# A change to a kernel

A Trainium2 kernel in Tile. Each change is traced through the code before it is run; then its result is given, and at the end why.

## The inputs

From the reference program:

~~~python
D_MODEL = 2048
BATCH = 1
SEQ = 512
DEPTH = 1
D_MIX = D_MODEL
D_RNN = D_MIX // 2
RNN_BLOCKS = 16
RNN_BLOCK = D_RNN // RNN_BLOCKS
CONV_WIDTH = 4
LRU_C = 8.0
MLA_HEADS = 8
QK_NOPE = 128
QK_ROPE = 64
V_HEAD = 128
D_ATT = MLA_HEADS * V_HEAD
Q_LORA = 512
KV_LORA = 512
ROPE_THETA = 10000.0
Q_BLOCK = 128
EPS = 1e-6
IN_SPLITS = (D_RNN, D_RNN, Q_LORA, KV_LORA, QK_ROPE, D_ATT)
D_IN = D_RNN + D_RNN + Q_LORA + KV_LORA + QK_ROPE + D_ATT
ADA_SCALE = 0.5
kernel_name = "hymba_rglru_mla_adaln_layer"
_drawn_inputs = setup_inputs
def setup_inputs(seed: int = 0) -> dict:
    key = jax.random.key(seed)
    ks = jax.random.split(key, 24)
    f32 = jnp.float32
    nrm = lambda k, shape, s: jax.random.normal(k, shape, f32) * s
    gain = lambda k, n: 1.0 + 0.02 * jax.random.normal(k, (DEPTH, n), f32)
    x = jax.random.normal(ks[0], (BATCH, SEQ, D_MODEL), f32)
    c = jax.random.normal(ks[1], (BATCH, D_MODEL), f32)
    offsets = jax.random.randint(ks[2], (BATCH, 1), 0, 1024, dtype=jnp.int32)
    positions = offsets + jnp.arange(SEQ, dtype=jnp.int32)[None, :]
    u = jax.random.uniform(ks[3], (DEPTH, D_RNN), f32, 0.9, 0.999)
    sl = u ** (1.0 / LRU_C)
    lru_lambda = jnp.log(sl) - jnp.log1p(-sl)
    return {
        "x": x,
        "c": c,
        "positions": positions,
        "w_ada": nrm(ks[4], (DEPTH, D_MODEL, 3 * D_MODEL), ADA_SCALE * D_MODEL ** -0.5),
        "b_ada": nrm(ks[5], (DEPTH, 3 * D_MODEL), 0.01),
        "w_in": nrm(ks[6], (DEPTH, D_MODEL, D_IN), D_MODEL ** -0.5),
        "conv_w": nrm(ks[7], (DEPTH, CONV_WIDTH, D_RNN), CONV_WIDTH ** -0.5),
        "conv_b": nrm(ks[8], (DEPTH, D_RNN), 0.01),
        "w_rg_a": nrm(ks[9], (DEPTH, RNN_BLOCKS, RNN_BLOCK, RNN_BLOCK), RNN_BLOCK ** -0.5),
        "b_rg_a": nrm(ks[10], (DEPTH, D_RNN), 0.01),
        "w_rg_x": nrm(ks[11], (DEPTH, RNN_BLOCKS, RNN_BLOCK, RNN_BLOCK), RNN_BLOCK ** -0.5),
        "b_rg_x": nrm(ks[12], (DEPTH, D_RNN), 0.01),
        "lru_lambda": lru_lambda,
        "q_a_norm": gain(ks[13], Q_LORA),
        "w_uq": nrm(ks[14], (DEPTH, Q_LORA, MLA_HEADS * (QK_NOPE + QK_ROPE)), Q_LORA ** -0.5),
        "kv_a_norm": gain(ks[15], KV_LORA),
        "w_ukv": nrm(ks[16], (DEPTH, KV_LORA, MLA_HEADS * (QK_NOPE + V_HEAD)), KV_LORA ** -0.5),
        "q_norm_nope": gain(ks[17], QK_NOPE),
        "q_norm_rope": gain(ks[18], QK_ROPE),
        "k_norm_nope": gain(ks[19], QK_NOPE),
        "k_norm_rope": gain(ks[20], QK_ROPE),
        "w_out": nrm(ks[21], (DEPTH, D_MIX, D_MODEL), D_MIX ** -0.5),
    }
def setup_inputs(seed=0):
    import zlib
    import numpy as np
    out = dict(_drawn_inputs(seed))
    spreads = {}
    factors = {'b_ada': 5.21,
     'conv_b': 8.0,
     'b_rg_a': 200.0,
     'b_rg_x': 64.0,
     'q_a_norm': 8.0,
     'w_uq': 3.6,
     'kv_a_norm': 8.0,
     'q_norm_nope': 8.0,
     'q_norm_rope': 8.0,
     'k_norm_nope': 8.0,
     'k_norm_rope': 8.0}
    for name, (base, spread) in spreads.items():
        noise = np.random.default_rng([zlib.crc32(name.encode()), seed]).standard_normal(out[name].shape)
        drawn = base * np.exp(spread * noise) if base else spread * noise
        out[name] = __import__('jax').numpy.asarray(drawn.astype(out[name].dtype))
    for name, factor in factors.items():
        out[name] = (out[name] * factor).astype(out[name].dtype)
    return out
~~~

## The kernel

This version passes the check below. Parts that the changes do not touch are left out, as marked.

~~~python
import itertools
import math
from contextlib import ExitStack, nullcontext
import numpy as np
import concourse.bass as bass
import concourse.bacc as bacc
import concourse.tile as tile
from concourse import mybir
from concourse.bass_utils import run_bass_kernel_spmd
F32 = mybir.dt.float32
F32R = mybir.dt.float32r
BF16 = mybir.dt.bfloat16
I32 = mybir.dt.int32
AF = mybir.ActivationFunctionType
ALU = mybir.AluOpType
AX = mybir.AxisListType
P = 128
S = 512
D = 2048
NK = D // P
NT = S // P
CHUNKS = ((0, 2), (2, 3), (5, 4), (9, 7))
EPS = 1e-6
MLA_H = 8
WIDE = (3, 2, 2)
NARROW = (3, 3, 3)
NPRE = 1
NPOST = 2
NF = 8
GROUP = (4, 2, 2, 1)
MORDER = tuple(range(8)) + tuple(range(20, 24)) + tuple(range(16, 20)) + tuple(range(8, 16)) + tuple(range(24, 32))
TK = (7, 10, 10, 10, 10)
GSTART = 22
NB0 = 0
NB1 = 1
P0 = 8
XA = 4
SETUP = (1, 2)
NACC = 6
GAHEAD = 5
GRATE = 1.7
BANKS = dict(u=(0, 1), f=(2,), sc=(4, 5), tp=(6,), op=(6,), tq=(7,), oa=(2, 3, 0, 1, 7, 4, 5, 6))
QUOTA = (13, 6, 5, 6, 10)
MAGIC = 12582912.0
C_BADA, C_CW, C_CB, C_BA, C_BX, C_LAM, C_QA, C_KVA, NVEC = 0, 48, 80, 88, 96, 104, 112, 116, 120
R_QN, R_KN, R_QR, R_KR, R_IF, R_ID, R_MK, NROW = 0, 128, 256, 320, 384, 416, 544, 672
TWO_PI = 2.0 * math.pi
def _cut(v, q):
    return round(v / q) * q
P1C = _cut(TWO_PI, 2.0 ** -9)
P2C = _cut(TWO_PI - P1C, 2.0 ** -21)
P3C = TWO_PI - P1C - P2C
def _mod2pi(v):
    return v - round(v / TWO_PI) * TWO_PI
C20, C8 = _mod2pi(2.0 ** 20), _mod2pi(256.0)
C20H, C8H = _cut(C20, 2.0 ** -9), _cut(C8, 2.0 ** -9)
INV_FREQ = np.array([
# ... lines 58 to 66 left out
def body(ctx, nc, tc, a):
    V, G, A, PE, DMA = nc.vector, nc.gpsimd, nc.scalar, nc.tensor, nc.sync
    last_tab = [None]
    def act(out, in_, func, **kw):
        return A.activation(out=out, in_=in_, func=func, **kw)
    def tab(out, in_, func, **kw):
        if last_tab[0] is None:
            i = act(out, in_, func, **kw)
        else:
            with tc.issue_after(last_tab[0]):
                i = act(out, in_, func, **kw)
        last_tab[0] = i.ins if hasattr(i, "ins") else i
        return i
    def stt(out, in0, scalar, in1, op0, op1, **kw):
        return V.scalar_tensor_tensor(out=out, in0=in0, scalar=scalar, in1=in1, op0=op0, op1=op1, **kw)
    mark = [None]
    def behind():
        return tc.issue_after(mark[0]) if mark[0] is not None else nullcontext()
    def ins_of(i):
        return i.ins if hasattr(i, "ins") else i
    def ts(o, i, s1, s2, o0, o1=None):
        if s2 is None:
            return V.tensor_scalar(out=o, in0=i, scalar1=s1, scalar2=None, op0=o0)
        return V.tensor_scalar(out=o, in0=i, scalar1=s1, scalar2=s2, op0=o0, op1=o1)
    def tt(o, x, y, op):
        return V.tensor_tensor(out=o, in0=x, in1=y, op=op)
    def split(hi, lo, src):
        act(hi, src, AF.Copy)
        tt(lo, src, hi.bitcast(F32), ALU.subtract)
    def mm(out, lhsT, rhs, start, stop, **kw):
        PE.matmul(out=out, lhsT=lhsT, rhs=rhs, start=start, stop=stop, **kw)
    def mm3(out, wh, wl, xh, xl, start, stop, **kw):
        mm(out, wh, xh, start, False, **kw)
        mm(out, wh, xl, False, False, **kw)
        mm(out, wl, xh, False, stop, **kw)
    def cols(i):
        return slice(i * P, (i + 1) * P)
    def mm_hi(out, wh, c0, xs, start):
        for i, (xh, xl) in enumerate(xs):
            mm(out, wh[:, cols(c0 + i)], xh, start and i == 0, False)
            mm(out, wh[:, cols(c0 + i)], xl, False, False)
    def mm_lo(out, wl, c0, xs, stop):
        for i, (xh, _) in enumerate(xs):
            mm(out, wl[:, cols(c0 + i)], xh, False, stop and i == len(xs) - 1)
    def mm3s(out, wh, wl, xs, start, stop):
        mm_hi(out, wh, 0, xs, start)
        mm_lo(out, wl, 0, xs, stop)
    def run(gen):
        for _ in gen:
            pass
    ctx.enter_context(tc.manual_schedule(engines={mybir.EngineType.SP}))
    cst = ctx.enter_context(tc.tile_pool(name="cst", bufs=1))
    pj = ctx.enter_context(tc.tile_pool(name="pj", bufs=1))
    big = ctx.enter_context(tc.tile_pool(name="big", bufs=1))
    psp = ctx.enter_context(tc.tile_pool(name="psp", bufs=1, space=bass.MemoryType.PSUM))
    wctx = ExitStack()
    WT = ("wraw", "whi", "wlo")
    wpool = [[wctx.enter_context(tc.tile_pool(name=t, bufs=1)) for t in WT], 2 * S, WIDE]
    p1ctx = ExitStack()
    p1 = p1ctx.enter_context(tc.tile_pool(name="p1", bufs=1))
    cyc = {}
    def banks(**kinds):
        for kind, lst in kinds.items():
            cyc[kind] = itertools.cycle(lst)
    def bank(kind, name):
        return psp.tile([P, S], F32, tag=f"b{next(cyc[kind])}", name=name)
    banks(mm=(0, 1, 2, 3, 4, 5), aux=(6, 7))
    def pjt(n, dt=F32, name=None):
        return pj.tile([P, S], dt, tag=f"pj{n}", name=name or f"pj{n}")
    def bigt(n, name, dt=F32):
        return big.tile([P, 2, S], dt, tag=f"B{n}", name=name)
    raws = itertools.cycle((None, None, None, 16, 17))
    def wtile(tag, name, dt=F32R):
        pools, n, bufs = wpool
        i = WT.index(tag)
        return pools[i].tile([P, n], dt, tag=tag, name=name, bufs=bufs[i])
    def wraw():
        n = next(raws) if wpool[1] > S and extra_raw[0] else None
        return wtile("wraw", "wraw", F32) if n is None else bigt(n, "wraw").rearrange("p k s -> p (k s)")
    extra_raw = [True]
    def wload(src, n):
        raw = wraw()
        DMA.dma_start(out=raw[:, :n], in_=src)
        hi, lo = wtile("whi", "whi"), wtile("wlo", "wlo")
        split(hi[:, :n], lo[:, :n], raw[:, :n])
        return hi, lo
    NB = 18
    vec = cst.tile([P, NVEC], F32, name="vec")
    row = cst.tile([P, NROW], F32, name="row")
    pos_i = p1.tile([P, NT], I32, name="pos_i")
    ident = row[:, R_ID:R_ID + P]
    ident_b = cst.tile([P, P], BF16, name="ident_b")
    mask_b = cst.tile([P, P], BF16, name="mask_b")
    ones = cst.tile([P, P], F32, name="ones")
    mhalf = cst.tile([P, 8], F32, name="mhalf")
    mod = cst.tile([P, 48], F32, name="mod")
    modh = cst.tile([P, 48], F32, name="modh")
    rl = cst.tile([P, 2, 2, NT], F32, name="rl")
    qtab = cst.tile([P, 2, NT, 64], F32, name="qtab")
    ktab = pjt(33, F32, "ktab").rearrange("p (f i c) -> p f i c", f=2, i=NT)
    sp8 = cst.tile([P, 8], F32, name="sp8")
    nsp8 = cst.tile([P, 8], F32, name="nsp8")
    kst_h = cst.tile([P, S], F32R, name="kst_h")
    kst_l = cst.tile([P, S], F32R, name="kst_l")
    crow = bigt(15, "crow")
    crow2 = bigt(14, "crow2")
    for i, t in enumerate((crow, crow2)):
        DMA.dma_start(out=t[0:1], in_=a["c"][:, i * 1024:(i + 1) * 1024])
    V.memset(ones, 1.0)
    G.memset(mhalf, -0.5)
    def rsq(out, ss, scale, n):
        G.tensor_scalar(out=out, in0=ss, scalar1=scale, scalar2=EPS, op0=ALU.mult, op1=ALU.add)
        G.tensor_tensor(out=out, in0=out, in1=mhalf[:, :n], op=ALU.pow)
    cb = p1.tile([P, 4, S], F32, name="cb")
    for q in range(4):
        cb_ps = bank("mm", "cb_ps")
        mm(cb_ps, ones[0:1, :], (crow, crow2)[q // 2][0:1, q % 2], True, True)
        tab(cb[:, q], cb_ps, AF.Silu)
    xt = {}
    xn = [0]
    def xslot(name):
        n = xn[0]
        xn[0] += 1
        return pjt((36, 37, 34, 35)[n % 4], F32, name)
    def xload(k, keep=False):
        xt[k] = pjt(34 + k, F32, f"x{k}") if keep else xslot(f"x{k}")
        DMA.dma_start(out=xt[k], in_=a["x"][k])
    an = [0]
    ttr_last = [None]
    def ttr(t, cv, j, first, last):
        with behind():
            ttr_last[0] = V.tensor_tensor_reduce(
                out=t, in0=t, in1=cv, op0=ALU.mult, op1=ALU.add, scale=1.0,
                scalar=vec[:, C_BADA + j:C_BADA + j + 1] if first else modh[:, j:j + 1],
                accum_out=(mod if last else modh)[:, j:j + 1])
    def ada(j, parts=1):
        t = p1.tile([P, 4, S], F32, tag="ada", name="ada", bufs=3)
        w = 4 // parts
        for n in range(parts):
            c = slice(n * w, (n + 1) * w)
            DMA.dma_start(out=t[:, c], in_=a["ada"][j][:, n * w * S:(n + 1) * w * S].rearrange("p (k s) -> p k s", k=w))
            ttr(t[:, c], cb[:, c], j, n == 0, n == parts - 1)
            yield
    def ada_late(j, cbt, ring):
        for hf in range(2):
            t = bigt(ring[an[0] % len(ring)], "ada")
            an[0] += 1
            DMA.dma_start(out=t, in_=a["ada"][j][:, hf * 1024:(hf + 1) * 1024].rearrange("p (k s) -> p k s", k=2))
            ttr(t, cbt[hf], j, hf == 0, hf == 1)
            yield
    def setup_rope():
        rt = bigt(12, "rt").rearrange("p k s -> p (k s)")
        tmp = lambda nm: rt[:, "abcde".index(nm) * P:("abcde".index(nm) + 1) * P]
        posf = p1.tile([P, NT], F32, tag="posf", name="posf")
        V.tensor_copy(out=posf, in_=pos_i)
        ang, nn, n2, xx, kk = tmp("a"), tmp("b"), tmp("c"), tmp("d"), tmp("e")
        for i in range(NT):
            ts(ang[:, i * 32:(i + 1) * 32], row[:, R_IF:R_IF + 32], posf[:, i:i + 1], None, ALU.mult)
        def rnd(o, i, s):
            ts(o, i, s, MAGIC, ALU.mult, ALU.add)
            ts(o, o, -MAGIC, None, ALU.add)
        def fma(o, i, s, o2):
            stt(o, i, s, o2, ALU.mult, ALU.add)
        rnd(nn, ang, 1.0 / 256.0)
        fma(ang, nn, -256.0, ang)
        rnd(n2, nn, 1.0 / 4096.0)
        fma(nn, n2, -4096.0, nn)
        ts(xx, n2, C20H, None, ALU.mult)
        fma(xx, nn, C8H, xx)
        rnd(kk, xx, 1.0 / TWO_PI)
        for c in (P1C, P2C, P3C):
            fma(xx, kk, -c, xx)
        fma(xx, n2, C20 - C20H, xx)
        fma(xx, nn, C8 - C8H, xx)
        rnd(kk, ang, 1.0 / TWO_PI)
        for c in (P1C, P2C, P3C):
            fma(ang, kk, -c, ang)
        tt(xx, xx, ang, ALU.add)
        rnd(kk, xx, 1.0 / TWO_PI)
        for c in (P1C, P2C, P3C):
            fma(xx, kk, -c, xx)
        ts(xx, xx, 3.1415925, -3.1415925, ALU.min, ALU.max)
        sn, cs = nn, n2
        tab(sn, xx, AF.Sin)
        tab(cs, xx, AF.Sin, scale=0.5)
        tt(cs, cs, cs, ALU.mult)
        ts(cs, cs, -2.0, 1.0, ALU.mult, ALU.add)
        sm = (128 + 64) ** -0.5
        ts(row[:, R_QN:R_QN + P], row[:, R_QN:R_QN + P], sm, None, ALU.mult)
        ts(row[:, R_QR:R_QR + 64], row[:, R_QR:R_QR + 64], sm, None, ALU.mult)
        for t, g0 in ((qtab, R_QR), (ktab, R_KR)):
            for f, sc in enumerate((cs, sn)):
                for hf in range(2):
                    gv = row[:, g0 + 32 * hf:g0 + 32 * hf + 32].rearrange("p (o c) -> p o c", o=1)
                    tt(t[:, f, :, 32 * hf:32 * hf + 32], sc.rearrange("p (i c) -> p i c", i=NT),
                       gv.broadcast_to([P, NT, 32]), ALU.mult)
        V.tensor_copy(out=ident_b, in_=ident)
        V.tensor_copy(out=mask_b, in_=row[:, R_MK:R_MK + P])
    def setup_sp():
        lam = vec[:, C_LAM:C_LAM + 8]
        tmp = lambda nm: p1.tile([P, 8], F32, tag="sp" + nm, name="sp" + nm)
        ab, s, y, y2, acc, rc = (tmp(x) for x in "abcdef")
        act(ab, lam, AF.Abs)
        tab(s, ab, AF.Sigmoid, scale=-1.0)
        ts(rc, s, -1.0, 2.0, ALU.mult, ALU.add)
        V.reciprocal(out=rc, in_=rc)
        tt(y, s, rc, ALU.mult)
        tt(y2, y, y, ALU.mult)
        V.memset(acc, 1.0 / 17.0)
        for kx in range(7, -1, -1):
            tt(acc, acc, y2, ALU.mult)
            ts(acc, acc, 1.0 / (2 * kx + 1), None, ALU.add)
        tt(acc, acc, y, ALU.mult)
        ts(rc, lam, -1.0, 0.0, ALU.mult, ALU.max)
        ts(rc, rc, 8.0, None, ALU.mult)
        stt(sp8, acc, 16.0, rc, ALU.mult, ALU.add)
        ts(nsp8, sp8, -1.0, None, ALU.mult)
    ss8 = p1.tile([P, 8], F32, name="ss8")
    sqj = bigt(13, "sqj").rearrange("p k s -> p (k s)")
    def xsq(i):
        for j in range(2):
            t = bigt(2 + 2 * i + j, "xtok").rearrange("p k s -> p (k s)")
            DMA.dma_start(out=t, in_=a["xtok"][i][:, j * 1024:(j + 1) * 1024])
            act(sqj, t, AF.Square, accum_out=ss8[:, j * 4 + i:j * 4 + i + 1])
            if j == 0:
                for k in range(KT0):
                    PE.transpose(xps[k][:, i * P:(i + 1) * P], t[:, k * P:(k + 1) * P], ident)
    hh, hl = {}, {}
    ada0 = [ada(16, 2), ada(0, 2)]
    KT0 = CHUNKS[0][1]
    DMA.dma_start(out=ident, in_=a["row"][:, R_ID:R_ID + P])
    xps = [bank("aux", "xps") for k in range(KT0)]
    for i in range(NT + 1):
        if i == XA:
            DMA.dma_start(out=vec, in_=a["vec"])
            ts(vec[:, 16:32], vec[:, 16:32], 1.0, None, ALU.add)
            run(ada0[0])
        if i < NT:
            xsq(i)
    for k in range(KT0):
        xt[k] = pjt(34 + k, F32, f"x{k}")
        V.tensor_copy(out=xt[k], in_=xps[k])
    rx = p1.tile([P, NT], F32, name="rx")
    G.tensor_tensor(out=rx, in0=ss8[:, 0:4], in1=ss8[:, 4:8], op=ALU.add)
    rsq(rx, rx, 1.0 / D, NT)
    rb_ps = bank("aux", "rb_ps")
    for i in range(NT):
        mm(rb_ps[:, i * P:(i + 1) * P], rx[:, i:i + 1].broadcast_to([P, P]), ident, True, True)
    rb = p1.tile([P, S], F32, tag="rb", name="rb")
    act(rb, rb_ps, AF.Copy)
    def make_h(k):
        if k >= CHUNKS[0][1]:
            xload(k)
            G.tensor_tensor(out=xt[k], in0=xt[k], in1=rb, op=ALU.mult)
        parts = 2 if k < KT0 else 1
        if k:
            yield from ada(16 + k, parts)
        yield from ada0[1] if k == 0 else ada(k, parts)
        x = xt[k]
        t = bigt(k, f"h{k}", F32R)
        hh[k], hl[k] = t[:, 0], t[:, 1]
        if k < CHUNKS[0][1]:
            stt(x, x, mod[:, 16 + k:17 + k], rb, ALU.mult, ALU.mult)
            ts(hh[k], x, mod[:, k:k + 1], None, ALU.add)
            i = stt(hl[k], x, mod[:, k:k + 1], hh[k].bitcast(F32), ALU.add, ALU.subtract)
            mark[0] = ins_of(i)
        else:
            act(hh[k], x, AF.Identity, scale=mod[:, 16 + k:17 + k], bias=mod[:, k:k + 1])
            act(x, x, AF.Identity, scale=mod[:, 16 + k:17 + k], bias=mod[:, k:k + 1])
            tt(hl[k], x, hh[k].bitcast(F32), ALU.subtract)
    run(make_h(0))
    NG = NF // 4
    wfs = {(k, n): bigt(6 + k * NG + n, "wfs", F32R) for k in range(KT0) for n in range(NG)}
    wfraw = {kn: pjt(16 + i, F32, "wfraw") for i, kn in enumerate(wfs)}
    def wf_load(k, n):
        raw = wfraw[k, n]
        DMA.dma_start(out=raw, in_=a["winf"][k, n])
        act(wfs[k, n][:, 0], raw, AF.Copy)
    def wf_lo(k, n):
        tt(wfs[k, n][:, 1], wfraw[k, n], wfs[k, n][:, 0].bitcast(F32), ALU.subtract)
    for n in range(NG):
        wf_load(0, n)
    los = iter(range(NG))
    for i, _ in enumerate(make_h(1)):
        if i >= NB0:
            with tc.issue_after(ins_of(ttr_last[0])):
                for n in itertools.islice(los, NB1):
                    wf_lo(0, n)
    for n in los:
        with behind():
            wf_lo(0, n)
    for n in range(NG):
        wf_load(1, n)
        with behind():
            wf_lo(1, n)
    DMA.dma_start(out=row[:, :R_ID], in_=a["row"][:, :R_ID])
    DMA.dma_start(out=row[:, R_MK:], in_=a["row"][:, R_MK:])
    DMA.dma_start(out=pos_i, in_=a["pos"])
    XR, GR, QC, KVC, GA, KR = 0, 8, 16, 20, 24, 32
    slot = {m: pjt(m) for m in range(33)}
    NCH = len(CHUNKS)
    def evac(ci, m, ps):
        if ci == 0:
            act(slot[m], ps, AF.Copy)
        else:
            tt(slot[m], ps, slot[m], ALU.add)
    def hs(ci):
        k0, kc = CHUNKS[ci]
        return [(hh[k], hl[k]) for k in range(k0, k0 + kc)]
    def proj_group(ci, g):
        kc, G = CHUNKS[ci][1], GROUP[ci]
        ms = MORDER[g * G:(g + 1) * G]
        wh, wl = wload(a[f"win{ci}"][g], G * kc * P)
        ps = [bank("mm", "pp") for _ in ms]
        for i in range(G):
            mm_hi(ps[i], wh, i * kc, hs(ci), True)
        for i, m in enumerate(ms):
            mm_lo(ps[i], wl, i * kc, hs(ci), True)
            evac(ci, m, ps[i])
    def proj_last(n, kind, parts):
        ps = bank(kind, "pp")
        kc = CHUNKS[LC][1]
        for k0, k1 in parts:
            wh, wl = wload(a[f"win{LC}"][n, :, k0 * P:k1 * P], (k1 - k0) * P)
            mm3s(ps, wh, wl, hs(LC)[k0:k1], k0 == 0, k1 == kc)
            if k1 == kc:
                evac(LC, MORDER[n], ps)
            yield
    def proj_first(ms):
        k0, kc = CHUNKS[0]
        ps = [bank("mm" if n < 6 else "aux", "pp") for n, m in enumerate(ms)]
        for k in range(k0, k0 + kc):
            for i, (w, h) in enumerate(((0, hh), (0, hl), (1, hh))):
                for n, m in enumerate(ms):
                    mm(ps[n], wfs[k, n // 4][:, w, (n % 4) * P:(n % 4 + 1) * P], h[k], k == k0 and i == 0, k == k0 + kc - 1 and i == 2)
        for n, m in enumerate(ms):
            evac(0, m, ps[n])
    def proj_kr(ci):
        k0, kc = CHUNKS[ci]
        ps = bank("mm", "pk")
        raw = wraw()
        DMA.dma_start(out=raw[:, :kc * 64], in_=a[f"wkr{ci}"])
        hl_ = wtile("whi", "wkhl")
        w3 = hl_[:, :kc * P].rearrange("p (k h c) -> p k h c", k=kc, h=2)
        r3 = raw[:, :kc * 64].rearrange("p (k c) -> p k c", k=kc)
        act(w3[:, :, 0], r3, AF.Copy)
        tt(w3[:, :, 1], r3, w3[:, :, 0].bitcast(F32), ALU.subtract)
        for i, (h, l) in enumerate(hs(ci)):
            mm(ps, hl_[:, cols(i)], h, i == 0, False)
            mm(ps, hl_[:, cols(i)], l, False, i == kc - 1)
        evac(ci, KR, ps)
    LC = NCH - 1
    for ci in range(LC):
        nk0, nkc = CHUNKS[ci + 1]
        hgen = itertools.chain.from_iterable(make_h(k) for k in range(nk0, nk0 + nkc))
        done = 0
        ng = 32 // GROUP[ci]
        g0 = NF // GROUP[ci] if ci == 0 else 0
        if ci == 0:
            proj_first(MORDER[:NF])
        for g in range(g0, ng):
            while done < 2 * nkc * (g + 1 - g0) // (ng - 1 - g0):
                next(hgen, None)
                done += 1
            if g == (g0 + ng) // 2:
                proj_kr(ci)
            proj_group(ci, g)
            if ci == SETUP[0] and g == SETUP[1]:
                with behind():
                    setup_rope()
            if ci == SETUP[0] and g == SETUP[1] + 3:
                setup_sp()
        run(hgen)
    p1ctx.close()
    extra_raw[0] = False
    rgctx = ExitStack()
    rg = rgctx.enter_context(tc.tile_pool(name="rg", bufs=1))
    LK0 = CHUNKS[-1][0]
    FREE = list(range(LK0)) + list(range(16, NB))
    kvt = [bigt(FREE[i], f"kvt{i}", F32R) for i in range(5)]
    XC = [FREE[5 + i] for i in range(4)]
    AL = [FREE[9 + i] for i in range(2)]
    xcn, aln = [0], [0]
    def half(tags, cnt, cache, name):
        n = cnt[0]
        cnt[0] += 1
        if n % 2 == 0:
            cache[0] = bigt(tags[(n // 2) % len(tags)], name)
        return cache[0][:, n % 2]
    xcc, alc = [None], [None]
    def tmp(name):
        return rg.tile([P, S], F32, tag="t", name=name, bufs=4)
    def rg_conv(m):
        w = lambda t: vec[:, C_CW + 8 * t + m:C_CW + 8 * t + m + 1]
        x = slot[XR + m]
        xc = half(XC, xcn, xcc, "xc")
        act(xc, x, AF.Identity, scale=w(3), bias=vec[:, C_CB + m:C_CB + m + 1])
        for s in (1, 2, 3):
            stt(xc[:, s:S], x[:, 0:S - s], w(3 - s), xc[:, s:S], ALU.mult, ALU.add)
        xs = rg.tile([P, 2, S], F32R, tag="xs", name="xs", bufs=2)
        xh, xl = xs[:, 0], xs[:, 1]
        split(xh, xl, xc)
        raw = rg.tile([P, 256], F32, tag="graw", name="graw", bufs=2)
        DMA.dma_start(out=raw, in_=a["wrg"][m])
        gh = rg.tile([P, 256], F32R, tag="gh", name="gh", bufs=2)
        gl = rg.tile([P, 256], F32R, tag="gl", name="gl", bufs=2)
# ... lines 473 to 477 left out
        tab(x, pr, AF.Sigmoid, bias=vec[:, C_BA + m:C_BA + m + 1])
        ig = tmp("ig")
        tab(ig, pi, AF.Sigmoid, bias=vec[:, C_BX + m:C_BX + m + 1])
        tt(xc, ig, xc, ALU.mult)
        return xc
    def rg_decay(m):
        r = slot[XR + m]
        al = half(AL, aln, alc, "al")
        tab(al, r, AF.Exp, scale=nsp8[:, m:m + 1])
        tab(r, r, AF.Tanh, scale=sp8[:, m:m + 1])
        a2 = tmp("a2")
        act(a2, al, AF.Square)
        stt(r, a2, 1.0, r, ALU.add, ALU.mult)
        return al
    def rg_scan(m, xc, al):
        r = slot[XR + m]
        tab(r, r, AF.Sqrt)
        tt(xc, r, xc, ALU.mult)
        V.tensor_tensor_scan(out=r, data0=al, data1=xc, initial=0.0, op0=ALU.mult, op1=ALU.add)
    def lat_stat(sq0, j, src):
        if j == 0:
            act(sq0, src, AF.Square)
            return
        sq = tmp("lsq")
        act(sq, src, AF.Square)
        tt(sq0, sq0, sq, ALU.add)
        if j == 3:
            ps = bank("aux", "lps")
            for i in range(NT):
                mm(ps[:, i:i + 1], sq0[:, i * P:(i + 1) * P], ones[:, 0:1], True, True)
            return ps
    def lat_fin(ps, which):
        ss = cst.tile([P, NT], F32, name=f"ls{which}")
        V.tensor_copy(out=ss, in_=ps[:, 0:NT])
        rsq(rl[:, which, 0, :], ss, 1.0 / 512.0, NT)
        tt(rl[:, which, 1, :], rl[:, which, 0, :], rl[:, which, 0, :], ALU.mult)
    def lat_split(hi, lo, src, gcol):
        act(hi, src, AF.Copy, scale=vec[:, gcol:gcol + 1])
        stt(lo, src, vec[:, gcol:gcol + 1], hi.bitcast(F32), ALU.mult, ALU.subtract)
# ... lines 517 to 521 left out
    def latent(m, base, which, hi, lo, gcol, cache=[None]):
        j = m - base
        if j == 0:
            cache[0] = rg.tile([P, S], F32, tag="lacc", name="lacc")
        lps = lat_stat(cache[0], j, slot[m])
        if j:
            hi[j] = pjt(m - 1, F32R, f"lat{m}")
        lat_split(hi[j], lo[j], slot[m], gcol + j)
        if j == 3:
            lat_fin(lps, which)
    def do_kr():
        tp = bank("aux", "krt")
        for i in range(NT):
            PE.transpose(tp[:, i * P:(i + 1) * P], slot[KR][:, i * P:(i + 1) * P], ident)
        t4 = tmp("kr4")
        act(t4, tp, AF.Copy)
        v4 = t4.rearrange("p (i h c) -> p i h c", i=NT, h=2)
        k_ = tmp("k_")
        k3 = k_[:, 0:256].rearrange("p (i c) -> p i c", i=NT)
        tt(k3, v4[:, :, 0], v4[:, :, 1], ALU.add)
        q3 = k_[:, 256:512].rearrange("p (i c) -> p i c", i=NT)
        act(q3, k3, AF.Square)
        sk = cst.tile([P, NT], F32, name="sk")
        V.tensor_reduce(out=sk, in_=q3, axis=AX.X, op=ALU.add)
        rsq(sk, sk, 1.0 / 64.0, NT)
        tt(k3, k3, sk.rearrange("p (i o) -> p i o", o=1).broadcast_to([P, NT, 64]), ALU.mult)
        ab = tmp("kab")
        A_ = ab[:, 0:256].rearrange("p (i c) -> p i c", i=NT)
        B_ = ab[:, 256:512].rearrange("p (i c) -> p i c", i=NT)
        tt(A_, k3, ktab[:, 0], ALU.mult)
        tt(B_, k3, ktab[:, 1], ALU.mult)
        tt(k3[:, :, 0:32], A_[:, :, 0:32], B_[:, :, 32:64], ALU.subtract)
        tt(k3[:, :, 32:64], B_[:, :, 0:32], A_[:, :, 32:64], ALU.add)
        eh = rg.tile([P, NT, 64], F32R, tag="eh", name="eh")
        act(eh, k3, AF.Copy)
        for dst in (kst_h, kst_l):
            tp = bank("aux", "ktp")
            e = tmp("ke").rearrange("p (i d c) -> p i d c", i=NT, d=2)
            for d in range(2):
                if dst is kst_h:
                    V.tensor_copy(out=e[:, :, d], in_=eh.bitcast(F32))
                else:
                    tt(e[:, :, d], k3, eh.bitcast(F32), ALU.subtract)
            for i in range(NT):
                PE.transpose(tp[:, i * P:(i + 1) * P], e[:, i].rearrange("p d c -> p (d c)"), ident)
            act(dst, tp, AF.Copy)
    yh, yl = {}, {}
    def fin_gr(m):
        yt = tmp("yt")
        tt(yt, slot[XR + m], slot[GR + m], ALU.mult)
        yh[m] = pjt(XR + m, F32R, f"yh{m}")
        yl[m] = pjt(GR + m, F32R, f"yl{m}")
        split(yh[m], yl[m], yt)
    banks(mm=(0, 1, 2, 3), aux=(4, 5, 6, 7))
    xcs, als = {}, {}
    for n, m in enumerate(MORDER[:24]):
        run(proj_last(n, "mm", ((0, 7),)))
        if n == 16:
            proj_kr(LC)
            do_kr()
        if n in (19, 23):
            for m in range(n - 19, n - 15):
                tab(slot[GR + m], slot[GR + m], AF.Silu)
            for m in range(n - 19, n - 15):
                fin_gr(m)
        if n in (4, 5):
            for t in (2 * n - 8, 2 * n - 7):
# ... lines 589 to 610 left out
    wpool[:] = [[ctx.enter_context(tc.tile_pool(name=t + "n", bufs=1)) for t in WT], S, NARROW]
    p3ctx = ExitStack()
    p3 = p3ctx.enter_context(tc.tile_pool(name="p3", bufs=1))
    HT = FREE[5:]
    banks(**BANKS)
    KT, QT = HT[0:3], HT[3:6]
    grp = {}
    def produce(g):
# ... lines 619 to 621 left out
        qp = [p3.tile([P, S], F32R, tag=f"qp{(2 * g + d) % 3}", name="qp") for d in range(2)]
# ... lines 623 to 638 left out
        def nope(pb, which, grow, dst):
            kt = [p3.tile([P, S], F32, tag="kt", name="kt", bufs=2) for _ in range(2)]
            s = p3.tile([P, 2, 4], F32, tag="hs", name="hs", bufs=2)
            for u in range(2):
                act(kt[u], pb[u], AF.Copy)
            for u in range(2):
                for q in range(4):
                    jk = p3.tile([P, P], BF16, tag="jk", name="jk")
# ... lines 647 to 668 left out
        def val(pb):
            for i in range(NT):
                for d in range(2):
                    c0 = (i % 2) * 256 + d * P
                    act(vt4[d][:, i], pb[i // 2][:, c0:c0 + P], AF.Copy, scale=rl[:, 0, 0, i:i + 1])
            yield
        def qpe():
# ... lines 676 to 680 left out
            qs = p3.tile([P, S], F32, tag="qa", name="qs")
# ... lines 682 to 686 left out
            o = p3.tile([P, S], F32, tag="qb", name="qo")
            act(o, tp, AF.Square)
            s = p3.tile([P, 8], F32, tag="hs8", name="hs8")
# ... lines 690 to 698 left out
            B_ = p3.tile([P, S], F32, tag="qa", name="qB")
# ... lines 700 to 706 left out
            oh = p3.tile([P, NT, 2, 64], F32R, tag="oh", name="oh", bufs=1)
            act(oh, o4, AF.Copy)
            yield
            for h in range(2):
                e = p3.tile([P, NT, 2, 64], F32, tag="qa", name="qe")
# ... lines 712 to 732 left out
    def attend(g):
        kT, qT, qp, vt4 = grp[g]
        for hd in range(2):
            h = 2 * g + hd
            PT = p3.tile([P, NT, S], F32, tag="PT", name="PT")
            def block(i):
# ... lines 739 to 747 left out
                nm = p3.tile([P, 1], F32, tag="nm", name="nm", bufs=4)
                sm = p3.tile([P, 1], F32, tag="sm", name="sm", bufs=4)
                V.tensor_reduce(out=nm, in_=sp[:, :n], axis=AX.X, op=ALU.max, negate=True)
                pr = p3.tile([P, S], F32, tag="pr", name="pr", bufs=2)
# ... lines 752 to 761 left out
            def pv():
# ... lines 763 to 766 left out
                yt = p3.tile([P, S], F32, tag="yt", name="yt")
# ... lines 768 to 771 left out
                (tab if h == MLA_H - 1 else act)(yh[8 + h], yt, AF.Copy)
                tt(yl[8 + h], yt, yh[8 + h].bitcast(F32), ALU.subtract)
                yield
            for i in range(NT):
                b = block(i)
                next(b)
                pipe.append(b)
                yield
            p = pv()
            next(p)
            pipe.append(p)
            yield
    YS = [QC + 3, KVC + 3, KR, 33, 34, KVC, KVC + 1, KVC + 2]
    ops = {}
    HV = [slice(0, S // 2), slice(S // 2, S)]
    def oproj(m, k0, k1, first, last, kind="oa"):
        halves = m == order[-1]
        if first:
            if halves:
                for i in range(2):
                    ops[m, i] = bank(kind, "oa")
            else:
                ops[m] = bank(kind, "oa")
        wh, wl = wload(a["wout"][m][:, k0 * P:k1 * P], (k1 - k0) * P)
        xs = [(yh[k], yl[k]) for k in range(k0, k1)]
        if halves:
            for i, t in enumerate(HV):
                mm3s(ops[m, i][:, t], wh, wl, [(xh[:, t], xl[:, t]) for xh, xl in xs], first, last)
        else:
            mm3s(ops[m], wh, wl, xs, first, last)
    cb2, acc = [], {}
    AT = list(range(LK0, 16))
    def load_c():
        for i in range(2):
            t = bigt(AT[5 + i], f"cbo{i}")
            DMA.dma_start(out=t, in_=a["c"].broadcast_to([P, D])[:, i * 1024:(i + 1) * 1024]
                          .rearrange("p (k s) -> p k s", k=2))
            cb2.append(t)
    silued, half, half3 = set(), set(), set()
    ring = AT[NACC // 2:5]
    order = list(range(NACC, NACC + 4)) + list(range(NACC)) + list(range(NACC + 4, 16))
    agen = itertools.chain.from_iterable(ada_late(32 + m, cb2, ring) for m in order)
    nada = [0]
    def gates(n):
        while nada[0] < min(32, n):
            next(agen)
            nada[0] += 1
    def paced():
        st = 0
        for n, _ in enumerate(fillers()):
            if cb2 and len(half) >= 0 and n >= GSTART:
                st += 1
                gates(int(st * GRATE))
            yield
    def fillers():
        for n, m in enumerate(MORDER[24:]):
            steps = proj_last(24 + n, "f", ((0, 4), (4, 7)))
            next(steps)
            yield
            next(steps)
            if n == 7:
                for mm_ in MORDER[24:]:
                    tab(slot[mm_], slot[mm_], AF.Silu)
                    silued.add(mm_)
            yield
        at = None
# ... lines 838 to 872 left out
    def advance():
        for g_ in list(pipe):
            try:
                next(g_)
            except StopIteration:
                pipe.remove(g_)
    fill = paced()
    done = [0]
    def ticks(prod, att, n, quota):
# ... lines 882 to 886 left out
        for s in range(n):
            advance()
            want = -(-7 * (s + 1) // n) if prod is not None else 0
            while pc < want:
                next(prod, None)
                pc += 1
            if att is not None:
                next(att, None)
            while done[0] < f0 + quota * (s + 1) // n:
                next(fill, None)
                done[0] += 1
    ticks(produce(0), None, TK[0], QUOTA[0])
    for g in range(4):
        ticks(produce(g + 1) if g < 3 else None, attend(g), TK[g + 1], QUOTA[g + 1])
    while pipe:
        advance()
        next(fill, None)
    run(fill)
    p3ctx.close()
    gates(32)
    XRT = FREE[0:5] + [HT[i] for i in (0, 1, 3)]
    xo = {}
    def oload(mp):
        xo[mp] = bigt(XRT[mp], "xo")
        for d in range(2):
            DMA.dma_start(out=xo[mp][:, d], in_=a["x"][2 * mp + d])
    def ofin(m, ps):
        r = xo[m // 2][:, m % 2]
        for i, t in enumerate(HV if m == order[-1] else [slice(0, S)]):
            stt(r[:, t], (ps if m != order[-1] else ops[m, i])[:, t], mod[:, 32 + m:33 + m], r[:, t], ALU.mult, ALU.add)
            A.dma_start(out=a["out"][m][:, t], in_=r[:, t])
    for n in range(GAHEAD):
        oload(order[2 * n] // 2)
    for m in order[4 + NPRE:4 + NPRE + NPOST]:
        oproj(m, 8, 12, True, False)
        half.add(m)
    for n, m in enumerate(order):
        ks = [(15, 16)] if m in half3 else [(12, 16)] if m in half else [(8, 12), (12, 16)]
        if m not in acc and m not in half:
            ks = [(0, 4), (4, 8)] + ks
        for k0, k1 in ks:
            oproj(m, k0, k1, k0 == 0 or (m in acc and k0 == 8), k1 == 16)
        if n % 2 == 0 and n // 2 + GAHEAD < 8:
            oload(order[2 * (n // 2 + GAHEAD)] // 2)
        if m in acc:
            tt(acc[m], ops[m], acc[m], ALU.add)
            ofin(m, acc[m])
        else:
            ofin(m, ops.get(m))
def _layout(x, c, positions, w_ada, b_ada, w_in, conv_w, conv_b, w_rg_a, b_rg_a, w_rg_x, b_rg_x, lru_lambda,
            q_a_norm, w_uq, kv_a_norm, w_ukv, q_norm_nope, q_norm_rope, k_norm_nope, k_norm_rope, w_out):
    f = np.float32
    con = np.ascontiguousarray
    d = {}
    d["x"] = con(x[0].T).reshape(NK, P, S)
    d["xtok"] = con(x[0]).reshape(NT, P, D)
    d["c"] = con(c).reshape(1, D)
    d["pos"] = con(positions[0].reshape(NT, P).T)
    d["ada"] = con(w_ada[0].T).reshape(48, P, D)
    w = w_in[0]
    cols = np.concatenate([w[:, 0:2048], w[:, 2048:2560], w[:, 2560:3072], w[:, 3136:4160]], axis=1)
    c4 = cols.reshape(NK, P, 32, P)
    c4 = c4[:, :, list(MORDER)]
    for ci, (k0, kc) in enumerate(CHUNKS):
        G = GROUP[ci]
        t = c4[k0:k0 + kc].reshape(kc, P, 32 // G, G, P)
        d[f"win{ci}"] = con(t.transpose(2, 1, 3, 0, 4)).reshape(32 // G, P, G * kc * P)
    kc = CHUNKS[0][1]
    d["winf"] = con(c4[:kc, :, :NF].reshape(kc, P, NF // 4, 4 * P).transpose(0, 2, 1, 3))
    kr4 = w[:, 3072:3136].reshape(NK, P, 64)
    for ci, (k0, kc) in enumerate(CHUNKS):
        d[f"wkr{ci}"] = con(kr4[k0:k0 + kc].transpose(1, 0, 2)).reshape(P, kc * 64)
    g = np.zeros((8, P, 2, P), f)
    for m in range(8):
        for gi, wr in enumerate((w_rg_a[0], w_rg_x[0])):
            for b in range(2):
                g[m, b * 64:(b + 1) * 64, gi, b * 64:(b + 1) * 64] = wr[2 * m + b]
    d["wrg"] = g.reshape(8, P, 256)
    uk = w_ukv[0].reshape(2, 2, P, 4, 2, 2, P)
    t = uk.transpose(3, 0, 2, 1, 5, 4, 6)
    d["wuk"] = con(t[:, :, :, :, 0].transpose(0, 2, 1, 3, 4, 5)).reshape(4, P, 1024)
    d["wuv"] = con(t[:, :, :, :, 1].transpose(0, 2, 1, 3, 4, 5)).reshape(4, P, 1024)
    uq = w_uq[0].reshape(2, 2, P, 4, 2, 192).transpose(3, 0, 2, 1, 4, 5)
    d["wqn"] = con(uq[..., 0:128].transpose(0, 2, 1, 3, 4, 5)).reshape(4, P, 1024)
    uq2 = w_uq[0].reshape(4, P, 4, 2, 192).transpose(2, 1, 0, 3, 4)
    d["wqp"] = con(uq2[..., 128:192]).reshape(4, P, 512)
    d["wout"] = con(w_out[0].reshape(16, P, 16, P).transpose(2, 1, 0, 3)).reshape(16, P, 2048)
    v = np.zeros((P, NVEC), f)
    v[:, 0:48] = b_ada[0].reshape(48, P).T
    v[:, C_CW:C_CW + 32] = conv_w[0].reshape(4, 8, P).transpose(2, 0, 1).reshape(P, 32)
    for col, arr in ((C_CB, conv_b), (C_BA, b_rg_a), (C_BX, b_rg_x), (C_LAM, lru_lambda)):
        v[:, col:col + 8] = arr[0].reshape(8, P).T
# ... lines 979 to 989 left out
def kernel(**inputs):
    arrays = _layout(**{k: np.asarray(v) for k, v in inputs.items()})
    nc = bacc.Bacc("TRN2", target_bir_lowering=False, num_devices=1, dynamic_dma_scratch_size=1024)
    a = {k: nc.dram_tensor("in_" + k, v.shape, mybir.dt.from_np(v.dtype), kind="ExternalInput").ap()
         for k, v in arrays.items()}
    a["out"] = nc.dram_tensor("out", (16, P, S), F32, kind="ExternalOutput").ap()
    with tile.TileContext(nc, schedule_with_timeline_sim=True) as tc:
        with ExitStack() as ctx:
            body(ctx, nc, tc, a)
    r = run_bass_kernel_spmd(nc, [{"in_" + k: v for k, v in arrays.items()}], core_ids=[0])
    o = np.asarray(r.results[0]["out"]).reshape(D, S)
    return np.ascontiguousarray(o.T).reshape(1, S, D)
~~~

## The check

Each version is built for the chip and then run in the instruction-level simulator with its race detector on. The run must end, and the outputs must be finite and agree with the reference within bounds. A version can fail by a data race, a semaphore race, a deadlock, NaN or inf, wrong values, a read of memory that it has not written, or a refusal by the build. The simulator fills memory that was never written with NaN and refuses most reads of bytes that still belong to an earlier tile. Tile gives a tile its slot at its first write; tiles of one tag take their slots in the order in which the code first writes them, while other ready work may be reordered; a deadlock over slots is found when the kernel is built.

## Change 1, to the kernel above

~~~diff
--- before.py
+++ after.py
@@ -34,8 +34,9 @@
 NB0 = 0
 NB1 = 1
 P0 = 8
-XA = 4
-SETUP = (1, 2)
+XA = (0, 6)
+SQ0 = (0, 5, 10, 15)
+SETUP = (0, 2)
 NACC = 6
 GAHEAD = 5
 GRATE = 1.7
@@ -153,7 +154,7 @@
     NB = 18
     vec = cst.tile([P, NVEC], F32, name="vec")
     row = cst.tile([P, NROW], F32, name="row")
-    pos_i = p1.tile([P, NT], I32, name="pos_i")
+    pos_i = cst.tile([P, NT], I32, name="pos_i")
     ident = row[:, R_ID:R_ID + P]
     ident_b = cst.tile([P, P], BF16, name="ident_b")
     mask_b = cst.tile([P, P], BF16, name="mask_b")
@@ -168,29 +169,31 @@
     nsp8 = cst.tile([P, 8], F32, name="nsp8")
     kst_h = cst.tile([P, S], F32R, name="kst_h")
     kst_l = cst.tile([P, S], F32R, name="kst_l")
-    crow = bigt(15, "crow")
-    crow2 = bigt(14, "crow2")
-    for i, t in enumerate((crow, crow2)):
-        DMA.dma_start(out=t[0:1], in_=a["c"][:, i * 1024:(i + 1) * 1024])
+    c4 = pjt(20, F32, "c4")[0:4]
+    DMA.dma_start(out=c4, in_=a["c"])
+    id4 = p1.tile([4, 4], F32, name="id4")
+    DMA.dma_start(out=id4, in_=a["row"][0:4, R_ID:R_ID + 4])
     V.memset(ones, 1.0)
     G.memset(mhalf, -0.5)
     def rsq(out, ss, scale, n):
         G.tensor_scalar(out=out, in0=ss, scalar1=scale, scalar2=EPS, op0=ALU.mult, op1=ALU.add)
         G.tensor_tensor(out=out, in0=out, in1=mhalf[:, :n], op=ALU.pow)
     cb = p1.tile([P, 4, S], F32, name="cb")
+    ch, cl = (pjt(21 + i, F32R, f"c4{n}")[0:4] for i, n in enumerate("hl"))
+    sel = pjt(23, F32R, "sel")[0:4].rearrange("p (q o) -> p q o", q=4)
+    V.tensor_copy(out=sel, in_=id4.rearrange("p (q o) -> p q o", o=1).broadcast_to([4, 4, P]))
+    tab(c4, c4, AF.Silu)
+    split(ch, cl, c4)
+    cps = [bank("mm", "cb_ps") for _ in range(4)]
+    for r in (ch, cl):
+        for q in range(4):
+            mm(cps[q], sel[:, q], r, r is ch, r is cl)
     for q in range(4):
-        cb_ps = bank("mm", "cb_ps")
-        mm(cb_ps, ones[0:1, :], (crow, crow2)[q // 2][0:1, q % 2], True, True)
-        tab(cb[:, q], cb_ps, AF.Silu)
+        if q % 2:
+            act(cb[:, q], cps[q], AF.Copy)
+        else:
+            V.tensor_copy(out=cb[:, q], in_=cps[q])
     xt = {}
-    xn = [0]
-    def xslot(name):
-        n = xn[0]
-        xn[0] += 1
-        return pjt((36, 37, 34, 35)[n % 4], F32, name)
-    def xload(k, keep=False):
-        xt[k] = pjt(34 + k, F32, f"x{k}") if keep else xslot(f"x{k}")
-        DMA.dma_start(out=xt[k], in_=a["x"][k])
     an = [0]
     ttr_last = [None]
     def ttr(t, cv, j, first, last):
@@ -215,9 +218,9 @@
             ttr(t, cbt[hf], j, hf == 0, hf == 1)
             yield
     def setup_rope():
-        rt = bigt(12, "rt").rearrange("p k s -> p (k s)")
-        tmp = lambda nm: rt[:, "abcde".index(nm) * P:("abcde".index(nm) + 1) * P]
-        posf = p1.tile([P, NT], F32, tag="posf", name="posf")
+        rt = [pjt(34 + i, F32, f"rt{i}") for i in range(2)]
+        tmp = lambda nm: rt["abcde".index(nm) // 4][:, cols("abcde".index(nm) % 4)]
+        posf = cst.tile([P, NT], F32, name="posf")
         V.tensor_copy(out=posf, in_=pos_i)
         ang, nn, n2, xx, kk = tmp("a"), tmp("b"), tmp("c"), tmp("d"), tmp("e")
         for i in range(NT):
@@ -264,7 +267,7 @@
         V.tensor_copy(out=mask_b, in_=row[:, R_MK:R_MK + P])
     def setup_sp():
         lam = vec[:, C_LAM:C_LAM + 8]
-        tmp = lambda nm: p1.tile([P, 8], F32, tag="sp" + nm, name="sp" + nm)
+        tmp = lambda nm: cst.tile([P, 8], F32, name="sp" + nm)
         ab, s, y, y2, acc, rc = (tmp(x) for x in "abcdef")
         act(ab, lam, AF.Abs)
         tab(s, ab, AF.Sigmoid, scale=-1.0)
@@ -281,43 +284,43 @@
         ts(rc, rc, 8.0, None, ALU.mult)
         stt(sp8, acc, 16.0, rc, ALU.mult, ALU.add)
         ts(nsp8, sp8, -1.0, None, ALU.mult)
-    ss8 = p1.tile([P, 8], F32, name="ss8")
-    sqj = bigt(13, "sqj").rearrange("p k s -> p (k s)")
-    def xsq(i):
-        for j in range(2):
-            t = bigt(2 + 2 * i + j, "xtok").rearrange("p k s -> p (k s)")
-            DMA.dma_start(out=t, in_=a["xtok"][i][:, j * 1024:(j + 1) * 1024])
-            act(sqj, t, AF.Square, accum_out=ss8[:, j * 4 + i:j * 4 + i + 1])
-            if j == 0:
-                for k in range(KT0):
-                    PE.transpose(xps[k][:, i * P:(i + 1) * P], t[:, k * P:(k + 1) * P], ident)
     hh, hl = {}, {}
+    KT0 = CHUNKS[0][1]
     ada0 = [ada(16, 2), ada(0, 2)]
-    KT0 = CHUNKS[0][1]
-    DMA.dma_start(out=ident, in_=a["row"][:, R_ID:R_ID + P])
-    xps = [bank("aux", "xps") for k in range(KT0)]
-    for i in range(NT + 1):
-        if i == XA:
-            DMA.dma_start(out=vec, in_=a["vec"])
-            ts(vec[:, 16:32], vec[:, 16:32], 1.0, None, ALU.add)
+    ss_ps = bank("aux", "ss_ps")
+    def xload(i):
+        if i in (0, 7):
+            for d in range(2):
+                xt[2 * i + d] = pjt((34, 36)[i // 7] + d, F32, f"x{2 * i + d}")
+                DMA.dma_start(out=xt[2 * i + d], in_=a["xp"][i][:, d * S:(d + 1) * S])
+        else:
+            t = bigt(8 + i, "xp")
+            DMA.dma_start(out=t, in_=a["xp"][i].rearrange("p (d s) -> p d s", d=2))
+            xt[2 * i], xt[2 * i + 1] = t[:, 0], t[:, 1]
+    sums = [None]
+    def xsq(k):
+        sq = pjt(24 + k % 4, F32, "sq")
+        act(sq, xt[k], AF.Square)
+        if k in SQ0:
+            sums[0] = sq
+        else:
+            tt(sums[0], sums[0], sq, ALU.add)
+        if k + 1 in SQ0 or k == NK - 1:
+            mm(ss_ps, ones, sums[0], k < SQ0[1], k == NK - 1)
+    DMA.dma_start(out=vec, in_=a["vec"])
+    ts(vec[:, 16:32], vec[:, 16:32], 1.0, None, ALU.add)
+    for i in range(NK // 2):
+        if i == XA[0]:
             run(ada0[0])
-        if i < NT:
-            xsq(i)
-    for k in range(KT0):
-        xt[k] = pjt(34 + k, F32, f"x{k}")
-        V.tensor_copy(out=xt[k], in_=xps[k])
-    rx = p1.tile([P, NT], F32, name="rx")
-    G.tensor_tensor(out=rx, in0=ss8[:, 0:4], in1=ss8[:, 4:8], op=ALU.add)
-    rsq(rx, rx, 1.0 / D, NT)
-    rb_ps = bank("aux", "rb_ps")
-    for i in range(NT):
-        mm(rb_ps[:, i * P:(i + 1) * P], rx[:, i:i + 1].broadcast_to([P, P]), ident, True, True)
+        if i == XA[1]:
+            next(ada0[1])
+        xload(i)
+        for d in range(2):
+            xsq(2 * i + d)
     rb = p1.tile([P, S], F32, tag="rb", name="rb")
-    act(rb, rb_ps, AF.Copy)
+    ts(rb, ss_ps, 1.0 / D, EPS, ALU.mult, ALU.add)
+    ts(rb, rb, -0.5, None, ALU.pow)
     def make_h(k):
-        if k >= CHUNKS[0][1]:
-            xload(k)
-            G.tensor_tensor(out=xt[k], in0=xt[k], in1=rb, op=ALU.mult)
         parts = 2 if k < KT0 else 1
         if k:
             yield from ada(16 + k, parts)
@@ -325,18 +328,17 @@
         x = xt[k]
         t = bigt(k, f"h{k}", F32R)
         hh[k], hl[k] = t[:, 0], t[:, 1]
-        if k < CHUNKS[0][1]:
-            stt(x, x, mod[:, 16 + k:17 + k], rb, ALU.mult, ALU.mult)
+        stt(x, x, mod[:, 16 + k:17 + k], rb, ALU.mult, ALU.mult)
+        if k < KT0:
             ts(hh[k], x, mod[:, k:k + 1], None, ALU.add)
-            i = stt(hl[k], x, mod[:, k:k + 1], hh[k].bitcast(F32), ALU.add, ALU.subtract)
+        else:
+            act(hh[k], x, AF.Identity, bias=mod[:, k:k + 1])
+        i = stt(hl[k], x, mod[:, k:k + 1], hh[k].bitcast(F32), ALU.add, ALU.subtract)
+        if k < KT0:
             mark[0] = ins_of(i)
-        else:
-            act(hh[k], x, AF.Identity, scale=mod[:, 16 + k:17 + k], bias=mod[:, k:k + 1])
-            act(x, x, AF.Identity, scale=mod[:, 16 + k:17 + k], bias=mod[:, k:k + 1])
-            tt(hl[k], x, hh[k].bitcast(F32), ALU.subtract)
     run(make_h(0))
     NG = NF // 4
-    wfs = {(k, n): bigt(6 + k * NG + n, "wfs", F32R) for k in range(KT0) for n in range(NG)}
+    wfs = {(k, n): bigt(4 + k * NG + n, "wfs", F32R) for k in range(KT0) for n in range(NG)}
     wfraw = {kn: pjt(16 + i, F32, "wfraw") for i, kn in enumerate(wfs)}
     def wf_load(k, n):
         raw = wfraw[k, n]
@@ -431,11 +433,6 @@
             if g == (g0 + ng) // 2:
                 proj_kr(ci)
             proj_group(ci, g)
-            if ci == SETUP[0] and g == SETUP[1]:
-                with behind():
-                    setup_rope()
-            if ci == SETUP[0] and g == SETUP[1] + 3:
-                setup_sp()
         run(hgen)
     p1ctx.close()
     extra_raw[0] = False
@@ -576,6 +573,10 @@
     xcs, als = {}, {}
     for n, m in enumerate(MORDER[:24]):
         run(proj_last(n, "mm", ((0, 7),)))
+        if n == SETUP[0]:
+            setup_rope()
+        if n == SETUP[1]:
+            setup_sp()
         if n == 16:
             proj_kr(LC)
             do_kr()
@@ -804,8 +805,7 @@
     def load_c():
         for i in range(2):
             t = bigt(AT[5 + i], f"cbo{i}")
-            DMA.dma_start(out=t, in_=a["c"].broadcast_to([P, D])[:, i * 1024:(i + 1) * 1024]
-                          .rearrange("p (k s) -> p k s", k=2))
+            DMA.dma_start(out=t, in_=a["c"][2 * i:2 * i + 2].rearrange("(o k) s -> o k s", o=1).broadcast_to([P, 2, S]))
             cb2.append(t)
     silued, half, half3 = set(), set(), set()
     ring = AT[NACC // 2:5]
@@ -908,8 +908,7 @@
     xo = {}
     def oload(mp):
         xo[mp] = bigt(XRT[mp], "xo")
-        for d in range(2):
-            DMA.dma_start(out=xo[mp][:, d], in_=a["x"][2 * mp + d])
+        DMA.dma_start(out=xo[mp], in_=a["xp"][mp].rearrange("p (d s) -> p d s", d=2))
     def ofin(m, ps):
         r = xo[m // 2][:, m % 2]
         for i, t in enumerate(HV if m == order[-1] else [slice(0, S)]):
@@ -938,9 +937,8 @@
     f = np.float32
     con = np.ascontiguousarray
     d = {}
-    d["x"] = con(x[0].T).reshape(NK, P, S)
-    d["xtok"] = con(x[0]).reshape(NT, P, D)
-    d["c"] = con(c).reshape(1, D)
+    d["xp"] = con(x[0].T.reshape(8, 2, P, S).transpose(0, 2, 1, 3)).reshape(8, P, 2 * S)
+    d["c"] = con(c).reshape(4, S)
     d["pos"] = con(positions[0].reshape(NT, P).T)
     d["ada"] = con(w_ada[0].T).reshape(48, P, D)
     w = w_in[0]
~~~

### Trace

1. The hunks, in order.
- Constants: `XA = (0, 6)`, new `SQ0 = (0, 5, 10, 15)`, `SETUP = (0, 2)`.
- `pos_i` moves from p1 to cst.
- c is loaded as `[4, S]` into pj20, plus `id4` [4,4]. The silu, `ch`, `cl`, `sel` use pj20 to pj23. Eight matmuls go into `cps`, banks 0 to 3, copied to `cb`.
- `xslot` and the old `xload` go.
- `setup_rope` scratch moves from B12 to pj34 and pj35; `posf` and the sp tiles move to cst.
- The token-major `xsq`, `ss8`, `xps` and the load of `ident` go. New `xload` fills pj34 to pj37 and B9 to B14. New `xsq` uses pj24 to pj27 and accumulates into `ss_ps`. `rb` comes from VectorE.
- `make_h` uses one formula; `wfs` moves from B6..B9 to B4..B7.
- The setup calls move into the last chunk's loop.
- `load_c`, `oload` and `_layout` follow the new `xp` and `c` layouts.

2. The broadcast of c. `sel[:, q]` is a [4, 128] stationary operand, row q ones and the others zero; `ch` is [4, 512]. The output is 128 by 512 fp32, one 2 KiB bank. `mm(cps[q], sel[:, q], r, r is ch, r is cl)` starts with `ch` and adds `cl`. Each of the four `cps` tiles has its own bank, so no start flag touches another group's bits; the Trainium skill states the clear covers the whole bank for the quadrants written, and no bank is shared here. `id4` is written by DMA from the corner of the identity before `sel` is made. This closes.

3. The x tiles. i=0 gives x0, x1 in pj34, pj35; i=1 gives x2, x3 in B9; i=4 gives x8, x9 in B12; i=6 gives x12, x13 in B14; i=7 gives x14, x15 in pj36, pj37. Does an h tile displace an x still needed? `bigt(k, ...)` for k=9 takes B9, whose x2 and x3 were consumed in chunk 1; k=12 takes B12, whose x8 and x9 were consumed earlier; k=14 takes B14, whose x12 and x13 were consumed by h12 and h13. Closed.

4. `wfs` in B4..B7: h4 takes B4 after `proj_first` has been traced, and the `wfs` readers there precede it. Tags 4 to 7 carry no x data. Closed.

5. The squares. The lines are `sq = pjt(24 + k % 4, F32, "sq")`, `act(sq, xt[k], AF.Square)`, then `if k in SQ0: sums[0] = sq`, else `tt(sums[0], sums[0], sq, ALU.add)`, and `mm(ss_ps, ones, sums[0], ...)` when k+1 is in SQ0 or `k == NK - 1`. The pool is `pj` with `bufs=1`, so each tag has one slot.
- k=0: the tile in pj24 becomes `sums[0]`.
- k=1, 2, 3: tiles in pj25, pj26, pj27, each added into the pj24 tile.
- k=4: 24 + 4 % 4 = 24, so a new tile of tag pj24.
Is the old pj24 tile free by then? k=4 is not in SQ0, so `sums[0]` is still the k=0 tile. The add at k=4 reads and writes it, and the matmul at k=4 (k+1 = 5 is in SQ0) reads it. Its release depends on both.

6. Following the wait. The square at k=4 is the first write of the new pj24 tile and needs the slot. The slot is freed only after the add at k=4 and its matmul. That add reads the new tile, so it needs the square. The cycle is square(4), add(4), release of the k=0 tile, square(4). No reordering can break it, as the data dependence is real and the tag has one slot.

7. The other groups. Group 5..9: `sums[0]` is tag 24 + 1 = pj25, and k=9 asks for 24 + 1 = pj25 again. Group 10..14: pj26 at k=10 and again at k=14. Group 15 is alone. Rotated by `k % 4`, four tags cannot carry groups of five squares, so the fault occurs three times. The first group decides.

8. The sum itself. `ss_ps` starts at k=4 (`k < SQ0[1]` is 4 < 5) and ends at k=15; the middle matmuls have start False. A ones stationary operand puts the total on all partitions, which suits `rb`. The arithmetic is sound if it could run. `ss_ps` is bank 6, read by `ts(rb, ss_ps, ...)` on VectorE, which may take one PSUM input.

9. The removed load of `ident`. The old line `DMA.dma_start(out=ident, in_=a["row"][:, R_ID:R_ID + P])` is deleted. Who now writes row columns 416 to 543? The printed loads are `row[:, :R_ID]`, columns 0 to 415, and `row[:, R_MK:]`, columns 544 to 671. `id4` is a separate tile. `setup_rope` then copies `ident` to `ident_b`, and `do_kr` transposes with `ident`. No printed line writes those bytes, so this would be a read of memory never written, met in the run.

10. The setup moves. `setup_rope` at n=0 uses pj34 and pj35, whose x0 and x1 ended with h1; `pos_i`, `posf` and the sp tiles are in cst, so closing p1 does not hurt them. `ktab` is first read in `do_kr` at n=16, after n=0. `sp8` is made at n=2, before the decays, whose exact lines are partly left out. Closed as far as printed.

11. `load_c` views two rows of c as [1, 2, 512] broadcast to 128 partitions, matching the half tile. `oload` takes [P, 2, S] from `xp[mp]`, rows 2mp and 2mp+1, matching the layout's transpose. Closed.

12. Weighing. Two faults stand. The slot cycle on pj24 is certain on every schedule and is met while the kernel is built. The unwritten identity columns would be met only in the simulator. The forecast is a deadlock over slots at the square for k=4.

Verdict before the run: it deadlocks (chance of passing: 2 in 100).

### Result

The version deadlocked.

~~~text
DeadlockException: Deadlock detected!
Tile sq_154 (needed by I-155, InstActivation from kernel.py::72) is waiting for a slot of tag 'pj24' of pool 'pj' (bufs=1); all of that tag's slots are held by sq_139.
Tile sq_173 (needed by I-174, InstActivation from kernel.py::72) is waiting for a slot of tag 'pj25' of pool 'pj' (bufs=1); all of that tag's slots are held by sq_158.
Tile sq_199 (needed by I-200, InstActivation from kernel.py::72) is waiting for a slot of tag 'pj26' of pool 'pj' (bufs=1); all of that tag's slots are held by sq_179.
Tile ada_390 (needed by I-391, InstDMACopy from kernel.py::210) is waiting for a slot of tag 'ada' (without tag= or offset=, a tile's tag is its name) of pool 'p1' (bufs=3); all of that tag's slots are held by ada_227, ada_234, ada_349.
Tile rt0_1786 (needed by I-1790, InstTensorScalarPtr from kernel.py::90) is waiting for a slot of tag 'pj34' of pool 'pj' (bufs=1); all of that tag's slots are held by x0_135.
If the tiles on a line above must be live at the same time, raise bufs= for their tag or give some of them another tag.
  line 994, in kernel: with tile.TileContext(nc, schedule_with_timeline_sim=True) as tc:
~~~

## Trying a fix

Steps 5 to 7 found this: sq_154 waits on sq_139 (`pj24`), sq_173 on sq_158, sq_199 on sq_179. The ada_390 and rt0_1786 lines likely follow, through `rb`. For groups of five in a plain rotation by k, five square tags are needed; pj28 is still unused. Step 9's unwritten identity columns are mended too.

~~~diff
--- before.py
+++ after.py
@@ -300,5 +300,5 @@
     sums = [None]
     def xsq(k):
-        sq = pjt(24 + k % 4, F32, "sq")
+        sq = pjt(24 + k % 5, F32, "sq")
         act(sq, xt[k], AF.Square)
         if k in SQ0:
@@ -362,5 +362,5 @@
         with behind():
             wf_lo(1, n)
-    DMA.dma_start(out=row[:, :R_ID], in_=a["row"][:, :R_ID])
+    DMA.dma_start(out=row[:, :R_MK], in_=a["row"][:, :R_MK])
     DMA.dma_start(out=row[:, R_MK:], in_=a["row"][:, R_MK:])
     DMA.dma_start(out=pos_i, in_=a["pos"])
~~~

With five tags, k=4 takes pj28, and k=5, 10 and 15 reuse pj24 only after the matmul of an earlier group has been traced. The load now covers columns 0 to 543, before `setup_rope` and `do_kr` read `ident`. No space is added. What remains is what the deadlock hid: VectorE `pow`, the moved setup, the left-out lines and rounding. These look sound as printed, so a pass is likely. Chance of passing: 84 in 100.

The patched version was refused by the build.

~~~text
DOES NOT COMPILE: (TensorScalarPtr: I-208)Source Kernel "kernel:"File "kernel.py",line 90 [INTERNAL_ERROR] [NCC_IXCG864] ISA check failed
 6# 0x000056249003259B in bin/walrus_driver
[cut]
~~~

### A second try, on top of the first

The slot deadlock is gone; a refusal it hid now shows. The message names I-208, a `TensorScalarPtr` at line 90, failing the ISA check; the rest is cut. The deadlock message placed rt0's multiply at line 90 too, so that is the `s2 is None` branch of `ts`. The square for k=14 was I-200, so I-208 falls just after the square and matmul for k=15. There change 1 added `ts(rb, rb, -0.5, None, ALU.pow)`, likely the refused one. The other operations sent through that branch, add and multiply, were already in the passing kernel; only `pow` is new. `rsq` takes `pow` through `G.tensor_tensor` against a tile of -0.5. A repair has to use that form at width `S`; `mhalf` has only 8 columns, so a full tile in pj29, unused until its slot m=29, supplies the exponent.

~~~diff
--- before.py
+++ after.py
@@ -320,5 +320,7 @@
     rb = p1.tile([P, S], F32, tag="rb", name="rb")
     ts(rb, ss_ps, 1.0 / D, EPS, ALU.mult, ALU.add)
-    ts(rb, rb, -0.5, None, ALU.pow)
+    nh = pjt(29, F32, "nh")
+    G.memset(nh, -0.5)
+    G.tensor_tensor(out=rb, in0=rb, in1=nh, op=ALU.pow)
     def make_h(k):
         parts = 2 if k < KT0 else 1
~~~

The patched line uses the instruction form of `rsq`, which the passing kernel built and ran, with plain contiguous operands. The multiply and add stay on VectorE, so GpSimd touches only SBUF. pj29 is free until the evacuation for m=29, which can wait for this read. No pool grows. What remains unseen is the selector matmuls, the moved setup and the later phases, which have not yet run in the simulator. Chance of passing: 85 in 100.

The patched version passed the check.

The pass bears out that the refused instruction was the VectorE `pow`, and that five square tags suffice. Together the two patches cure all three faults for the check; they were not run on a chip. The last one gives up only the one-instruction power on VectorE, now a memset and a GpSimd `pow`. The first try's "look sound as printed" was false of that `pow`. The second try's "has to use that form" was too strict: any form that the build accepts and that gives the same values would do. The identity load was not tested alone.

## Why change 1 failed

A tag with one slot frees it only after its tile's last reader, so a running sum must not share a tag with a term added to it. The rule comes from the code and the message. Before the change the squares went to `sqj` and their sums to `ss8` through `accum_out`, so no square waited on a sum.

The second rule is that an operation has to be legal for the engine and instruction that carry it. The runs bear this out: `pow` as a VectorE `tensor_scalar` was refused, and `G.tensor_tensor` with a tile of -0.5 built and passed. That patch changed both the engine and the instruction, so the runs do not tell which of the two the build objected to. Before the change `rx` got its power through `rsq`, in that form.

The third is that most reads need every byte they cover to have a writer, as those of `ident` do here. The deleted load of `ident` was the only printed one for columns 416 to 543 of `row`.

On a chip. The build stops while the instructions are being ordered, so no program exists and nothing reaches a chip.

The trace in hindsight. The forecast was right. Steps 5 and 6 decided it, and step 7's groups are in the message too. The first result settled the slot cycle and nothing later. Step 9's unwritten identity was not reached, as the build stopped first; the patched version loads those columns. Step 8 found the arithmetic sound "if it could run" and asked only whether VectorE may read `ss_ps`, not whether it may take the `pow` that follows; the build refused that. Step 12's "Two faults stand" was therefore one short. The patched version's pass bears out step 8's sum. Step 10 rested partly on left-out lines for the decays, and the pass agrees with it.

To carry over. Where a running sum lives in a rotating set of single-slot tags, list the tag of every term in each group and check that none repeats the accumulator's tag before the sum's last reader. Where an operation moves to another engine or instruction, check that the new form accepts it.
